# A change to a kernel

A Trainium2 kernel in raw Bass. Each change is traced through the code before it is run; then its result is given, and at the end why.

## The inputs

From the reference program:

~~~python
D_MODEL = 1024
BATCH = 1
SEQ = 256
DEPTH = 2
N_HEADS_ATTN = 8
HEAD_DIM = 64
N_KV_GROUPS = 2
HEADS_PER_GROUP = N_HEADS_ATTN // N_KV_GROUPS
D_ATTN = N_HEADS_ATTN * HEAD_DIM
D_KV = N_KV_GROUPS * HEAD_DIM
D_CONV = D_MODEL - D_ATTN
CONV_WIDTH = 3
CMP_BLOCK = 32
CMP_STRIDE = 16
CMP_OVERLAP = CMP_BLOCK // CMP_STRIDE
CMP_HIDDEN = 256
SEL_BLOCK = 64
SEL_RATIO = SEL_BLOCK // CMP_STRIDE
N_SELECT = 16
WINDOW = 512
Q_BLOCK = 128
ROPE_THETA = 500000.0
ROPE_DIM = HEAD_DIM // 4
D_FF = 2816
N_GATES = 3 * N_HEADS_ATTN
D_IN_PROJ = D_ATTN + 6 * D_KV + N_GATES + 3 * D_CONV
EPS = 1e-6
NEG_INF = -1e30
FORCE_SCORE = 1e9
MAX_POS_OFFSET = 1024
SCALE = 1.0 / math.sqrt(HEAD_DIM)
DEPTH_2 = 1
GRID_W = 64
CTX_LEN = 256
N_MOD = 6
F_GROUPS = 8
F_GROUP_DIM = 128
F_WIDTH = F_GROUPS * F_GROUP_DIM
D_INNER = 2 * D_MODEL
N_HEADS = D_INNER // HEAD_DIM
N_GROUPS = 4
HEADS_PER_GROUP_2 = N_HEADS // N_GROUPS
D_STATE = 128
BC_WIDTH = N_GROUPS * D_STATE
CONV_K = 5
CHUNK = 128
def setup_inputs(seed=0):
    out = dict(first_inputs(seed))
    for name, value in second_inputs(seed + 1).items():
        if name != "x":
            out[name + "_2"] = value
    return out
def setup_inputs(seed=0):
    import zlib
    import numpy as np
    out = dict(_drawn_inputs(seed))
    spreads = {}
    factors = {'cmp_pe_k': 8.0,
     'cmp_pe_v': 3.398,
     'ctx_2': 8.0,
     'c_ctx_2': 6.061,
     'b_mod_2': 3.707,
     'norm1_w_2': 7.136,
     'norm2_w_2': 3.548,
     'conv_b_2': 8.0,
     'd_skip_2': 64.0,
     'ssd_norm_w_2': 8.0,
     'b_router_2': 8.0,
     'b_gate_up_2': 8.0,
     'b_down_2': 42.027}
    for name, (base, spread) in spreads.items():
        noise = np.random.default_rng([zlib.crc32(name.encode()), seed]).standard_normal(out[name].shape)
        drawn = base * np.exp(spread * noise) if base else spread * noise
        out[name] = __import__('jax').numpy.asarray(drawn.astype(out[name].dtype))
    for name, factor in factors.items():
        out[name] = (out[name] * factor).astype(out[name].dtype)
    return out
~~~

## The kernel

This version passes the check below. Parts that the changes do not touch are left out, as marked.

~~~python
import numpy as np
import concourse.bass as bass
from concourse import mybir
F32 = mybir.dt.float32
F32R = mybir.dt.float32r
I32 = mybir.dt.int32
U32 = mybir.dt.uint32
ALU = mybir.AluOpType
ACT = mybir.ActivationFunctionType
AX = mybir.AxisListType
P = 128
SEQ = 256
MT = SEQ // P
D = 1024
KD = D // P
# ... lines 16 to 18 left out
CHUNK = 4096
RING = 3
HALF = CHUNK // 2
# ... lines 22 to 28 left out
CMP_BLOCK, CMP_STRIDE, CMP_HIDDEN = 32, 16, 256
N_CMP = SEQ // CMP_STRIDE - 1
NCP = 16
# ... lines 32 to 34 left out
assert FF_TAIL == 256 and KF == 22
WORK = 23456
# ... lines 37 to 42 left out
N_EXP, TOP_K = 32, 4
# ... lines 44 to 48 left out
N_SLOTS, GROUP = 8, 4
SHARED = {name: sem for sem, names in {
# ... lines 51 to 54 left out
    "second_act": "conv_silu tap_first cx_hi acs_hi turn_out softplus d_exp h0 cbT dec_exp z_out z_silu gate AB_odd uT_hi y_hi hx_hi g_out mix_hi masks",
    "second_pe": "conv_mm conv_turned cumsum acs_turned state_c cb seg state off diag z_mm four_t four_d g_spread y_turned mix_turned",
    "router_pe": "logits_T logits counts W_turned shift_mm",
    "router_act": "top_exp WT",
# ... lines 59 to 61 left out
class Signals:
# ... lines 63 to 70 left out
    def up(self, name, *key):
        step = 16 if name.startswith("dma_") else 1
        sem = self.sem(name)
        count = self.n[SHARED.get(name, name)] = self.n[SHARED.get(name, name)] + step
        if key:
            assert (name, key) not in self.marks, (name, key)
            self.marks[name, key] = count
        return sem, step
    def at(self, name, *key, back=0):
        sem, n = self.sem(name), self.known.get((name, key), 1)
# ... lines 81 to 100 left out
    def after_loop(self, name, key, turns):
        return self.sem(name), (turns - 1) * self.known.get(("per turn", name), 0) + self.known.get((name, key), 1)
def view(t, off, *dims):
    n = int(np.prod(dims))
    a = t[:, off:off + n]
    if len(dims) == 1:
        return a
    names = "abcd"[:len(dims)]
    return a.rearrange(f"p ({' '.join(names)}) -> p {' '.join(names)}", **dict(zip(names, dims)))
# ... lines 110 to 117 left out
def constants():
# ... lines 119 to 122 left out
    end = np.arange(NCP) * CMP_STRIDE + CMP_BLOCK - 1
    ok = (end[None, None, :] <= (i[:, None] + P * np.arange(MT)[None, :])[:, :, None]) & (np.arange(NCP) < N_CMP)
# ... lines 125 to 131 left out
def constants_2():
# ... lines 133 to 143 left out
    c["slot"] = np.tile(i[None, :], (P, 1))
    c["row_of"] = (i[:, None] % N_EXP == np.arange(N_EXP + 1)[None, :] % N_EXP).astype(np.float32)
# ... lines 146 to 155 left out
    at, off = {}, 0
    for k, v in c.items():
        at[k] = (off, v.shape[1])
        off += v.shape[1]
    return at, np.concatenate([v.astype(np.float32) for v in c.values()], axis=1)
# ... lines 161 to 170 left out
for _n, _w in (("norm1", 8), ("norm2", 8), ("ssd_norm", 16), ("conv_w", 32 * 6), ("dt_bias", 64), ("a_log", 64),
               ("d_skip", 32), ("w_router", KD * N_EXP), ("b_router", N_EXP)):
# ... lines 173 to 177 left out
        self.h, self.k, self.width, self.chunk, self.j, self.buf, self.after = h, k, width, chunk, j, buf, after
class Chunk:
    def __init__(self, c, src, kt, width, slot, before):
        self.c, self.src, self.kt, self.width, self.slot, self.before, self.halves = c, src, kt, width, slot, before, []
        self.j0 = 0
class Kernel:
    def __init__(self, nc, t, known):
        self.nc, self.t = nc, t
        self.s = Signals(nc, known)
        self.stat = self.sb("stat", [P, 64])
        self.rope = self.sb("rope", [P, 2, MT, ROPE_HALF])
        ring_f, ring_r = self.both("ring", RING * CHUNK)
        self.ring = [ring_f[:, i * CHUNK:(i + 1) * CHUNK] for i in range(RING)]
        self.ring_lo = [ring_r[:, i * CHUNK:(i + 1) * CHUNK] for i in range(RING)]
# ... lines 192 to 205 stand in the diff
        self.stat_i = self.sb("stat_i", [P, 1], I32)[:, :]
        self.ident = self.const("ident")
        self.causal_r = self.work_r[:, WORK - 432:WORK - 176]
        self.plan_stream()
    def sb(self, name, shape, dt=F32):
        return self.nc.alloc_sbuf_tensor(name, shape, dt)
    def both(self, name, floats):
        at = self.nc.sbuf_base
        f = self.sb(name, [P, floats])
        assert self.nc.sbuf_base == at + 4 * floats
        return f, self.nc.alloc_sbuf_tensor_at(name + "_r", [P, floats], F32R, offset=at)
    def const(self, name):
        off, n = self.cat[name]
        return self.consts[:, off:off + n]
    def plan_stream(self):
# ... lines 221 to 224 left out
        for layer in range(DEPTH):
            for part in range(3):
# ... lines 227 to 232 left out
                for c in range(N_DOWN):
                    n = min(4, KF - 4 * c)
                    self.add_chunk(t["stream1"][layer, at + 2 * N_GU + 1 + c, :, 0:n * D], n, D, True)
        n_mod = N_MOD * D // 512
# ... lines 237 to 242 left out
        for i, c in enumerate((bf_c, bb_c, *x_c, bf_c, cf_c, bb_c, cb_c, *x_c)):
# ... lines 244 to 252 left out
        for c in (n_mod + 23, n_mod + 24, *range(n_mod + 19, n_mod + 23), n_mod + 25, n_mod + 26):
            self.add_chunk(t["stream2"][c], 4, D, True)
        self.raw = [chunk for chunk in self.chunks if not chunk.halves]
        self.pe_raw = self.pe_half = self.act_half = self.dve_half = 0
    def plan_mixer(self, own, mod):
        for c, w in enumerate((512, 512, Z_COLS - 1024, 512, 512)):
# ... lines 259 to 263 left out
        for c in range(6):
            self.add_chunk(mod[c], KD, 512, False)
            if c == 3:
                u_part = self.add_chunk(own[9], 4, D, True)
                self.used[u_part.c] = u_part.c + 2.5
        self.add_chunk(own[8], 4, D, True)
    def add_chunk(self, src, kt, width, split, by_column=False):
        slot = min(range(self.n_slots), key=lambda i: self.used[self.in_slot[i].c] if self.in_slot[i] else (i - 1) % RING - RING)
        chunk = self.in_slot[slot] = Chunk(len(self.chunks), src, kt, width, slot, self.in_slot[slot])
        self.used[chunk.c] = chunk.c
        self.chunks.append(chunk)
        if split:
            n = 2 if kt * width > HALF else 1
            for j in range(n):
                h, buf = len(self.halves), min(range(self.n_hi), key=lambda b: self.hi_user[b][0])
# ... lines 279 to 284 left out
    def sp_stream(self):
        sp, up = self.nc.sync, self.s.up
        for ch in self.chunks:
            for j in range(0 if ch.halves else -(-ch.kt * ch.width // HALF)):
                if ch.before:
                    sp.wait_ge(*self.free_at(ch.before, ch.j0 + j))
                cols = slice(j * HALF, min((j + 1) * HALF, ch.kt * ch.width))
                to = slice(ch.j0 * HALF + cols.start, ch.j0 * HALF + cols.stop)
                sp.dma_start(self.ring[ch.slot][:, to], ch.src[:, cols]).then_inc(
                    *up(f"dma_ring{ch.slot}_{ch.j0 + j}", ch.c))
            for half in ch.halves:
# ... lines 296 to 298 left out
                if half.h:
                    sp.dma_start(self.ring[ch.slot][:, half.j * HALF:half.j * HALF + n],
                                 ch.src[:, half.j * n:(half.j + 1) * n]).then_inc(*up(f"dma_ring{ch.slot}_{half.j}", ch.c))
# ... lines 302 to 307 left out
    def part(self, half, ring):
        return ring[half.chunk.slot][:, half.j * HALF:half.j * HALF + half.k * half.width]
    def act_split(self, n=1):
        act, at, up = self.nc.scalar, self.s.at, self.s.up
        for half in self.halves[self.act_half:self.act_half + n]:
            if half.h == 0:
                act.wait_ge(*at("dma_first_half", 0))
            else:
                act.wait_ge(*at(f"dma_ring{half.chunk.slot}_{half.j}", half.chunk.c))
# ... lines 317 to 322 left out
        dve, at, up = self.nc.vector, self.s.at, self.s.up
# ... lines 324 to 332 left out
        pool, at, up = self.nc.gpsimd, self.s.at, self.s.up
# ... lines 334 to 338 left out
    def pe_take(self, wait=True):
# ... lines 340 to 347 left out
    def pe_take_raw(self):
        chunk = self.raw[self.pe_raw]
        self.pe_raw += 1
        for j in range(-(-chunk.kt * chunk.width // HALF)):
            self.nc.tensor.wait_ge(*self.s.at(f"dma_ring{chunk.slot}_{chunk.j0 + j}", chunk.c))
        return chunk, view(self.ring[chunk.slot], chunk.j0 * HALF, chunk.kt, chunk.width)
    def matmul3(self, out, a, a_at, w, w_at, start, stop):
        for n, (x, y) in enumerate(((0, 0), (0, 1), (1, 0))):
# ... lines 356 to 358 left out
        pe, at, up = self.nc.tensor, self.s.at, self.s.up
# ... lines 360 to 374 left out
    def pe_first(self, st, banks):
        pe, at, up = self.nc.tensor, self.s.at, self.s.up
        parts = [self.pe_take(wait=False) for j in range(2)]
        first, second = self.tiles_in
        for m in self.tiles_in:
            for j, (half, w) in enumerate(parts):
# ... lines 381 to 398 left out
        pe, at, up = self.nc.tensor, self.s.at, self.s.up
# ... lines 400 to 417 left out
    def pe_last(self, actT, k0, st, part_ready, inside=None):
        pe, at, up = self.nc.tensor, self.s.at, self.s.up
        parts = [self.pe_take(wait=False) for j in range(2)]
# ... lines 421 to 425 left out
        for i, (j, k, m) in enumerate(order):
            half, w = parts[j]
# ... lines 428 to 443 left out
    def act_rstd(self, st, src, width, col):
        act, at, up = self.nc.scalar, self.s.at, self.s.up
        for m in range(MT):
            if m:
                act.wait_ge(*at("sum_sq", st, m - 1))
            act.activation(self.squares[:, 0:width], src[:, m, :], ACT.Square, scale=width ** -0.5,
                           accum_out=self.stat[:, col + m:col + m + 1]).then_inc(*up("sum_sq", st, m))
    def pool_rstd(self, st, col):
        pool, at, up = self.nc.gpsimd, self.s.at, self.s.up
# ... lines 453 to 458 left out
        pool, at, up = self.nc.gpsimd, self.s.at, self.s.up
# ... lines 460 to 465 left out
        act, at, up = self.nc.scalar, self.s.at, self.s.up
# ... lines 467 to 470 left out
        dve, at, up = self.nc.vector, self.s.at, self.s.up
# ... lines 472 to 475 left out
        pe, at, up = self.nc.tensor, self.s.at, self.s.up
# ... lines 477 to 488 left out
        act, at, up = self.nc.scalar, self.s.at, self.s.up
# ... lines 490 to 501 left out
        dve, at, up = self.nc.vector, self.s.at, self.s.up
# ... lines 503 to 516 left out
        pe, at, up = self.nc.tensor, self.s.at, self.s.up
# ... lines 518 to 523 left out
        act, at, up = self.nc.scalar, self.s.at, self.s.up
# ... lines 525 to 529 left out
    def dve_turn_x(self, st, gain, m, h):
        dve, at, up = self.nc.vector, self.s.at, self.s.up
        dve.wait_ge(*at("turn_hi", st, m, h))
        for k in range(4):
            to = (slice(None), 4 * h + k, slice(m * P, (m + 1) * P))
            i = dve.scalar_tensor_tensor(self.xT[1][to], self.bank[4 + 2 * m + h][:, k * P:(k + 1) * P],
                                         gain[:, 4 * h + k:4 * h + k + 1], self.xT[0][to].bitcast(F32),
                                         ALU.mult, ALU.subtract)
        i.then_inc(*up("turn_lo", st, m, h))
    def act_joint(self, st, done, scale):
        act, at, up = self.nc.scalar, self.s.at, self.s.up
        first = self.tiles[0]
        for m in self.tiles:
            act.wait_ge(*(at("first_tile", st) if m == first else at(*done)))
            for h in range(2):
                if m != first or h:
                    act.wait_ge(*self.s.last("post_sq"))
                act.activation(self.squares[:, 0:512], self.bank[2 * m + h][:, :], ACT.Square, scale=D ** -0.5 / scale,
# ... lines 548 to 554 left out
        pool, at, up = self.nc.gpsimd, self.s.at, self.s.up
# ... lines 556 to 562 left out
        dve, at, up = self.nc.vector, self.s.at, self.s.up
# ... lines 564 to 582 left out
        self.squares = view(self.work, 0, D)
# ... lines 584 to 595 left out
        at = self.layer * N_LAYER_COLS + LAYER_COLS[name][0]
# ... lines 597 to 604 left out
    def pe_ffn(self, st):
        pe, at, up = self.nc.tensor, self.s.at, self.s.up
# ... lines 607 to 635 left out
        for m in range(MT):
            pe.wait_ge(*at("silu", st, i - 1, m))
# ... lines 638 to 642 left out
    def act_ffn(self, st):
        act, at, up = self.nc.scalar, self.s.at, self.s.up
# ... lines 645 to 662 left out
        for i in range(N_GU + 1):
# ... lines 664 to 669 left out
            for m in range(MT):
                act.activation(self.sig[i % 2][:, m, 0:width], self.bank[self.gate_banks(i)[m]][:, 0:width], ACT.Silu,
                               scale=self.stat[:, m:m + 1]).then_inc(*up("silu", st, i, m))
# ... lines 673 to 698 left out
    def dve_ffn(self, st):
        dve, at, up = self.nc.vector, self.s.at, self.s.up
# ... lines 701 to 719 left out
        for i in range(N_GU + 1):
# ... lines 721 to 726 left out
            for m in range(MT):
                up_part = (self.bank[self.up_banks(i)[m]][:, :] if i < N_GU
                           else self.bank[self.gate_banks(i)[m]][:, width:2 * width])
                dve.wait_ge(*at("silu", st, i, m))
# ... lines 731 to 755 left out
        self.before, self.gain, self.next = before, self.gain_of(pre), following
# ... lines 757 to 763 left out
        act, at, up = self.nc.scalar, self.s.at, self.s.up
# ... lines 765 to 771 left out
        for which in range(2):
# ... lines 773 to 776 left out
        dve, at, up, last = self.nc.vector, self.s.at, self.s.up, self.s.last
# ... lines 778 to 791 left out
        for which, quarter in ((0, 0.25), (1, 0.0)):
# ... lines 793 to 808 left out
    def dve_rotate(self, dst, src, m, nh, tmp, key):
        dve, up, last = self.nc.vector, self.s.up, self.s.last
# ... lines 811 to 817 left out
        dve.tensor_tensor(dst[:, :, ROPE_HALF:2 * ROPE_HALF], t[2], t[3], ALU.add).then_inc(*up("rotated", *key))
        dve.wait_ge(*last("rotated"))
    def mixer_views(self):
        at = [0]
        def take(*dims):
            v = view(self.work, at[0], *dims)
            at[0] += int(np.prod(dims))
            return v
        self.squares = take(D)
# ... lines 827 to 844 left out
        at[0] = scratch
# ... lines 846 to 855 left out
        pool, at, up = self.nc.gpsimd, self.s.at, self.s.up
# ... lines 857 to 877 left out
    def pe_turned(self, srcs, b, name, *key):
        for i, src in enumerate(srcs):
            for m in range(MT):
                tr = self.nc.tensor.transpose(self.bank[b][:, i * SEQ + m * P:i * SEQ + (m + 1) * P], src(m), self.ident)
        tr.then_inc(*self.s.up(name, *key))
    def pe_scores(self, st, i):
        pe, at, up, bank = self.nc.tensor, self.s.at, self.s.up, self.bank
# ... lines 885 to 901 left out
        pe, at, up, bank = self.nc.tensor, self.s.at, self.s.up, self.bank
# ... lines 903 to 915 left out
        pe, at, up = self.nc.tensor, self.s.at, self.s.up
# ... lines 917 to 928 left out
        pe, at, up, bank, ident = self.nc.tensor, self.s.at, self.s.up, self.bank, self.ident
# ... lines 930 to 986 left out
        pe, at, up = self.nc.tensor, self.s.at, self.s.up
# ... lines 988 to 1000 left out
        pe, up = self.nc.tensor, self.s.up
# ... lines 1002 to 1008 left out
        pe, at = self.nc.tensor, self.s.at
# ... lines 1010 to 1014 left out
        pe, at, up = self.nc.tensor, self.s.at, self.s.up
# ... lines 1016 to 1024 left out
        pe, at, up = self.nc.tensor, self.s.at, self.s.up
# ... lines 1026 to 1037 left out
        pe, at, up, bank = self.nc.tensor, self.s.at, self.s.up, self.bank
# ... lines 1039 to 1051 left out
        pe, at, up = self.nc.tensor, self.s.at, self.s.up
# ... lines 1053 to 1059 left out
        pe, at, up, bank = self.nc.tensor, self.s.at, self.s.up, self.bank
# ... lines 1061 to 1071 left out
        pe, at, up, bank = self.nc.tensor, self.s.at, self.s.up, self.bank
# ... lines 1073 to 1083 left out
        pe, at, up = self.nc.tensor, self.s.at, self.s.up
# ... lines 1085 to 1091 left out
        pe, at, up = self.nc.tensor, self.s.at, self.s.up
# ... lines 1093 to 1097 left out
        pe, at, up, bank = self.nc.tensor, self.s.at, self.s.up, self.bank
# ... lines 1099 to 1112 left out
        pe, at, up, bank = self.nc.tensor, self.s.at, self.s.up, self.bank
# ... lines 1114 to 1123 left out
        dve, at, up = self.nc.vector, self.s.at, self.s.up
# ... lines 1125 to 1130 left out
        dve, at, up = self.nc.vector, self.s.at, self.s.up
# ... lines 1132 to 1141 left out
        act, at, up = self.nc.scalar, self.s.at, self.s.up
# ... lines 1143 to 1155 left out
        act, up = self.nc.scalar, self.s.up
# ... lines 1157 to 1159 left out
        act, at = self.nc.scalar, self.s.at
# ... lines 1161 to 1166 left out
        act, at, up = self.nc.scalar, self.s.at, self.s.up
# ... lines 1168 to 1172 left out
        act, at, up, bank = self.nc.scalar, self.s.at, self.s.up, self.bank
# ... lines 1174 to 1247 left out
        act, at, up = self.nc.scalar, self.s.at, self.s.up
# ... lines 1249 to 1253 left out
        act, at, up = self.nc.scalar, self.s.at, self.s.up
# ... lines 1255 to 1260 left out
    def dve_turn_o(self, st, m):
        dve, at, up = self.nc.vector, self.s.at, self.s.up
        dve.wait_ge(*at("turn_hi", (st, "o"), m))
        for k in range(4):
            to = (slice(None), k, slice(m * P, (m + 1) * P))
# ... lines 1266 to 1269 left out
        dve, at, up = self.nc.vector, self.s.at, self.s.up
# ... lines 1271 to 1274 left out
        act, at, up = self.nc.scalar, self.s.at, self.s.up
# ... lines 1276 to 1284 left out
        dve, at, up = self.nc.vector, self.s.at, self.s.up
# ... lines 1286 to 1294 left out
        dve, at, up = self.nc.vector, self.s.at, self.s.up
# ... lines 1296 to 1304 left out
        dve, at, up, last = self.nc.vector, self.s.at, self.s.up, self.s.last
# ... lines 1306 to 1323 left out
        dve, at, up = self.nc.vector, self.s.at, self.s.up
# ... lines 1325 to 1332 left out
        dve, at, up, last, bank = self.nc.vector, self.s.at, self.s.up, self.s.last, self.bank
# ... lines 1334 to 1425 left out
        dve, at, up = self.nc.vector, self.s.at, self.s.up
# ... lines 1427 to 1432 left out
        dve, at, up = self.nc.vector, self.s.at, self.s.up
# ... lines 1434 to 1438 left out
        dve, at, up, last, att = self.nc.vector, self.s.at, self.s.up, self.s.last, self.att
# ... lines 1440 to 1454 left out
        dve, at, up, last, att = self.nc.vector, self.s.at, self.s.up, self.s.last, self.att
# ... lines 1456 to 1471 left out
        pool, at, up, last = self.nc.gpsimd, self.s.at, self.s.up, self.s.last
# ... lines 1473 to 1483 left out
        dve, at, up = self.nc.vector, self.s.at, self.s.up
# ... lines 1485 to 1489 left out
        self.before, self.next = before, following
# ... lines 1491 to 1507 left out
        at = -(-(1024 + n2 + N_COLS_2) // 32) * 32
# ... lines 1509 to 1517 left out
        self.src = [w(14336, KD, SEQ), view(self.ring[2], 0, KD, SEQ)]
# ... lines 1519 to 1567 left out
        pool, up, t = self.nc.gpsimd, self.s.up, self.t
# ... lines 1569 to 1573 left out
        act, at, up = self.nc.scalar, self.s.at, self.s.up
# ... lines 1575 to 1578 left out
        for src, dst in ((self.ident, self.ident_r), (self.con["neg_f"], self.neg_r[0]), (self.con["neg_b"], self.neg_r[1]),
                         (self.con["group_of"], self.group_r)):
# ... lines 1581 to 1583 left out
        dve, at, up = self.nc.vector, self.s.at, self.s.up
# ... lines 1585 to 1709 left out
    def dve_conv(self, n):
# ... lines 1711 to 1714 left out
        for tap in (0, 1, 3, 4):
            s = tap - 2
            to = acc[:, max(0, -s):SEQ - max(0, s)]
# ... lines 1718 to 2094 left out
    def pe_gates(self, c):
        free = [("z_out", 5, m) for m in range(MT)] if c == 0 else [("dec_exp", 15, m) for m in range(MT)] if c == 1 else \
            [("gate", c - 2, m) for m in range(MT)]
        self.gate_done2[c] = self.pe_wide(self.hx, (2 * (c % 2), 2 * (c % 2) + 1), free)
    def pe_dense(self):
# ... lines 2100 to 2115 left out
        for i, part in enumerate((2, 5)):
# ... lines 2117 to 2133 left out
        for c in (2, 3):
            for m in range(MT):
                pe.wait_ge(*at("gate", c, m))
# ... lines 2137 to 2180 left out
    def act_gate(self, c):
        act, at, up = self.nc.scalar, self.s.at, self.s.up
        act.wait_ge(*at(*self.gate_done2[c]))
        for m in range(MT):
            act.activation(self.gates2[c // 2][:, m, (c % 2) * 512:(c % 2 + 1) * 512], self.bank[2 * (c % 2) + m][:, :],
                           ACT.Sigmoid).then_inc(*up("gate", c, m))
# ... lines 2187 to 2190 left out
    def act_y_squares(self, m):
        act, at, up = self.nc.scalar, self.s.at, self.s.up
        act.wait_ge(*at("z_mul", m))
        for j in range(2):
            act.wait_ge(*self.s.last("sum_sq"))
            act.activation(self.squares[:, 0:D], self.y[:, m, j * D:(j + 1) * D], ACT.Square, scale=D_INNER ** -0.5,
                           accum_out=self.stat[:, 20 + 2 * m + j:21 + 2 * m + j]).then_inc(*up("sum_sq", "y", m, j))
    def act_dense(self):
# ... lines 2199 to 2214 left out
        for i, (part, dst) in enumerate(((2, self.g1), (5, self.g2))):
# ... lines 2216 to 2245 left out
    def dve_dense(self):
# ... lines 2247 to 2276 left out
        dve.wait_ge(*at("gate", 3, 1))
# ... lines 2278 to 2291 left out
        def turned_lo(m, h):
            dve.wait_ge(*at("mix_hi", m, h))
            to = (slice(None), slice(4 * h, 4 * h + 4), slice(m * P, (m + 1) * P))
            dve.tensor_tensor(self.mixT[1][to], bank[4 + 2 * m + h][:, :].rearrange("p (k n) -> p k n", k=4),
                              self.mixT[0][to].bitcast(F32), ALU.subtract).then_inc(*up("mix_lo", m, h))
# ... lines 2297 to 2338 left out
    def dve_second(self):
        self.dve_projections()
        for u in range(16):
            self.dve_unit(u)
        self.dve_dense()
    def pool_second(self):
        self.pool_projections()
        self.pool_dense()
    def second(self, before):
        self.before = before
        self.conv_half, self.piece_done = {}, {}
        self.gate_done2 = {}
        self.pool_second()
        self.pe_second()
        self.act_second()
        self.dve_second()
    def moe_views(self):
        at = [self.base]
        slot5 = WORK - CHUNK - 256
        def take(*dims):
            v = view(self.work, at[0], *dims)
            at[0] += int(np.prod(dims))
            assert at[0] <= slot5, at[0]
            return v
# ... lines 2363 to 2372 stand in the diff
        assert at[0] == 9728
        self.xg, self.a, self.aT, self.yb = take(KD, SLOTS), take(512), take(4, 2, SLOTS), take(512)
        self.Pm, self.PW, self.PT = take(MT, SLOTS), take(MT, 2 * SLOTS), take(MT * P)
        self.col_half, self.sel = take(2 * SLOTS), view(self.work_r, at[0], 2 * SLOTS)
        at[0] += 2 * SLOTS
# ... lines 2378 to 2384 stand in the diff
        self.idx_u = take(MT, 8).bitcast(U32)
        self.g2_rows = take(512)
    def bias_rows(self, m, h):
        return slice(64 * h + 32 * m, 64 * h + 32 * m + 32)
    def pool_router(self):
        pool, at, up, t = self.nc.gpsimd, self.s.at, self.s.up, self.t
        pool.wait_ge(*at("mix_turned", 1, 1))
        gate_up = t["b_gate_up"].rearrange("e (a h n) -> e a h n", a=2, h=2)
        for h in range(2):
            for part in range(2):
                rows = slice(64 * h + 32 * part, 64 * h + 32 * part + 32)
                pool.dma_start(self.bias[rows], gate_up[:, :, h]).then_inc(*up("dma_bias", h, part))
        for m in range(MT):
            for h in range(2):
                pool.dma_start(self.b_down[self.bias_rows(m, h), :], t["b_down"][:, h * 512:(h + 1) * 512]).then_inc(
# ... lines 2400 to 2413 left out
    def pe_shift(self):
# ... lines 2415 to 2417 left out
        for k in range(KD):
            mm = pe.matmul(self.bank[4][:, 0:N_EXP], self.mod_T[:, 3, k, 0:1].broadcast_to([P, P]), w_r[:, k, :],
                           start=(k == 0), stop=(k == KD - 1))
        mm.then_inc(*up("shift_mm", 0))
    def dve_shift(self):
        dve, at, up = self.nc.vector, self.s.at, self.s.up
        dve.wait_ge(*at("shift_mm", 0))
        dve.tensor_tensor(self.shifted, self.bank[4][:, 0:N_EXP], self.col2["b_router"], ALU.add).then_inc(*up("shifted", 0))
# ... lines 2426 to 2428 left out
    def pe_router(self):
# ... lines 2430 to 2448 left out
        pe.wait_ge(*at("route", "by_group"))
        for m in range(MT):
            mm = pe.matmul(bank[1][:, m * N_EXP:(m + 1) * N_EXP], self.by_group[:, m * P:(m + 1) * P],
                           self.con["row_of"][:, 0:N_EXP], start=True, stop=True)
# ... lines 2453 to 2463 left out
    def pe_b_down(self):
# ... lines 2465 to 2470 left out
        pe.wait_ge(*at("WT", 0))
# ... lines 2472 to 2484 left out
    def act_router(self):
# ... lines 2486 to 2492 left out
        for m in range(MT):
# ... lines 2494 to 2496 left out
            act.activation(self.squares, self.x[:, m, :], ACT.Square, scale=D ** -0.5,
                           accum_out=self.stat[:, m:m + 1]).then_inc(*up("sum_sq", "h2", m))
        for m in range(MT):
            act.wait_ge(*at("rstd", "h2", m))
            act.activation(self.xs[:, m, :], self.x[:, m, :], ACT.Identity,
                           scale=self.stat[:, m:m + 1]).then_inc(*up("scaled", "h2", m))
        act.wait_ge(*at("route", "top"))
        for m in range(MT):
            act.activation(self.ew[:, m, 0:TOP_K], self.top[:, m, 0:TOP_K], ACT.Exp, bias=self.sums[:, m:m + 1],
                           accum_out=self.sums[:, 2 + m:3 + m]).then_inc(*up("top_exp", m))
    def act_b_down(self):
        act, at, up = self.nc.scalar, self.s.at, self.s.up
        act.wait_ge(*at("W_turned", 0))
        act.copy(self.WT, self.bank[2][:, 0:P]).then_inc(*up("WT", 0))
    def dve_router(self):
# ... lines 2512 to 2521 left out
        dve.tensor_copy(self.by_group, bank[0][:, 0:SEQ]).then_inc(*up("route", "by_group"))
        dve.wait_ge(*at("logits", 0))
        for m in range(MT):
            dve.wait_ge(*at("rstd", "h2", m))
            dve.scalar_tensor_tensor(logits[:, m, :], bank[1][:, m * N_EXP:(m + 1) * N_EXP], self.stat[:, m:m + 1],
# ... lines 2527 to 2537 left out
        experts = self.con["slot"][:, 0:N_EXP].unsqueeze(1).unsqueeze(1).broadcast_to([P, MT, TOP_K, N_EXP])
        dve.tensor_tensor(eq, experts, spread(idx_f[:, :, 0:TOP_K], 3, N_EXP), ALU.is_equal).then_inc(*up("route"))
# ... lines 2540 to 2546 left out
        dve.scalar_tensor_tensor(rank[:, :, 0:N_EXP], bank[2][:, 0:64].rearrange("p (m n) -> p m n", m=MT), 1.0, M, ALU.add,
# ... lines 2548 to 2550 left out
        dve.tensor_tensor(ew[:, :, 0:TOP_K], ew[:, :, 0:TOP_K], spread(sums[:, 4:6], 2, TOP_K), ALU.mult).then_inc(*up("route"))
        dve.wait_ge(*last("route"))
        dve.tensor_tensor(self.W4, eq, spread(ew[:, :, 0:TOP_K], 3, N_EXP), ALU.mult).then_inc(*up("route"))
        dve.wait_ge(*last("route"))
        dve.tensor_reduce(W, self.W4.rearrange("p m k n -> p m n k"), AX.X, ALU.add).then_inc(*up("route", "W"))
# ... lines 2556 to 2561 left out
        dve.tensor_scalar(weight[:, :, 0:N_EXP], W, 1.0 / 1.702, None, ALU.mult).then_inc(*up("route"))
        dve.wait_ge(*last("route"))
        for r in range(1, ROUNDS):
            dve.tensor_scalar(self.over[:, r:r + 1], sums[:, 6:7], r * SLOTS + 0.5, 1.0 if r == 1 else 0.0, ALU.is_gt,
                              ALU.add).then_inc(*up("route"))
        dve.wait_ge(*last("route"))
        dve.tensor_reduce(sums[:, 7:8], self.over[:, 1:ROUNDS], AX.X, ALU.add).then_inc(*up("route"))
        dve.wait_ge(*last("route"))
        dve.tensor_copy(self.stat_i, sums[:, 7:8]).then_inc(*up("route", "rounds"))
    def dve_rounds(self):
        dve, up, last = self.nc.vector, self.s.up, self.s.last
        for r in range(1, ROUNDS):
            cols = slice(r * N_EXP, (r + 1) * N_EXP)
            dve.tensor_scalar(self.rank[:, :, cols], self.rank[:, :, 0:N_EXP], -float(r * SLOTS), None,
                              ALU.add).then_inc(*up("route"))
            dve.tensor_copy(self.weight[:, :, cols], self.weight[:, :, 0:N_EXP]).then_inc(*up("route"))
        dve.wait_ge(*last("route"))
    def slot_of(self, e, q):
# ... lines 2580 to 2594 stand in the diff
            self.nc.sync.wait_ge(*self.s.at(f"used_w{slot}", use - 1))
            self.sp_chunk(c, slot, "first", use)
    def sp_turn(self, first):
        last_use = 6 * GROUP // N_SLOTS - 1
        for c in range(6 * GROUP):
            use, slot = divmod(c, N_SLOTS)
            self.nc.sync.wait_ge(*(self.s.at(f"used_w{slot}", use - 1, back=-1) if use else
                                   self.s.at(f"used_w{slot}", last_use)))
            self.sp_chunk(first + c, slot, "next", use)
    def pe_gather(self, key, ks=range(KD)):
        pe, up, bank = self.nc.tensor, self.s.up, self.bank
        for k in ks:
            for m in range(MT):
                mm = pe.matmul(bank[k // 4][:, k * SLOTS:(k + 1) * SLOTS], self.xs[:, m, k * P:(k + 1) * P], self.Pm[:, m, :],
                               start=(m == 0), stop=(m == MT - 1))
            if k % 4 == 3:
                mm.then_inc(*up("gathered", *key, k // 4))
    def act_gather(self, key):
        act, at, up = self.nc.scalar, self.s.at, self.s.up
        act.wait_ge(*at("gathered", *key, 0))
# ... lines 2615 to 2617 left out
        i.then_inc(*up("xg_left", *key))
    def dve_gather(self, key):
        dve, at, up = self.nc.vector, self.s.at, self.s.up
        dve.wait_ge(*at("gathered", *key, 1))
# ... lines 2622 to 2624 left out
        i.then_inc(*up("xg_right", *key))
    def dve_choose(self, column, key):
        for m in range(MT):
            i = self.nc.vector.tensor_scalar(self.Pm[:, m, :], self.con["slot"][:, 1:SLOTS + 1], self.rank[:, m, column], None,
                                             ALU.is_equal)
        i.then_inc(*self.s.up("Pm", *key))
    def dve_weigh(self, e, column, key):
        dve, up = self.nc.vector, self.s.up
        slot2 = spread(self.con["slot"][:, 1:SLOTS + 1], 1, 2)
# ... lines 2634 to 2636 left out
        dve.tensor_scalar(self.sel, self.col_half, self.con["row_of"][:, e], None, ALU.mult).then_inc(*up("PW", *key))
# ... lines 2638 to 2644 left out
    def pe_pair(self, q, par, bank, lhsT, k0, start, stop):
        slot, use = self.slot_of(par, q)
        self.nc.tensor.wait_ge(*self.s.at(f"dma_w{slot}", "next", use, back=1))
        w = self.w_tiles(slot)
# ... lines 2649 to 2652 left out
        mm.then_inc(*self.s.up(f"used_w{slot}", use))
    def before_it(self, par, name, *key):
        return self.s.at(name, *key, par - 1) if par else self.s.at(name, *key, GROUP - 1, back=1)
# ... lines 2656 to 2686 left out
    def act_expert(self, par):
# ... lines 2688 to 2691 left out
        act.activation(self.silu, self.gate, ACT.Silu, scale=1.702).then_inc(*up("swish", par))
# ... lines 2693 to 2695 left out
    def dve_expert(self, par, e, column):
# ... lines 2697 to 2699 left out
        dve.tensor_scalar(self.gate, bank[0][:, :], 7.0, None, ALU.min).then_inc(*up("gate_min", par))
# ... lines 2701 to 2704 left out
        dve.scalar_tensor_tensor(self.a, self.a, 1.0, self.silu, ALU.add, ALU.mult).then_inc(*up("a", par))
# ... lines 2706 to 2708 left out
        slot, use = self.slot_of(par, 5)
        dve.wait_ge(*at(f"used_w{slot}", use))
# ... lines 2711 to 2760 left out
    def experts(self):
# ... lines 2762 to 2766 left out
        turns = N_EXP // GROUP
        with nc.Fori(0, rounds, engines=workers) as r:
            with nc.Fori(0, turns, engines=workers) as i:
                s.loop(r * turns + i)
                for par in range(GROUP):
                    self.pe_expert(par)
                    self.act_expert(par)
                    self.dve_expert(par, i * GROUP + par, r * N_EXP + i * GROUP + par)
# ... lines 2775 to 2781 left out
    def pool_end(self):
        pool, at, up, t = self.nc.gpsimd, self.s.at, self.s.up, self.t
        pool.wait_ge(*at("x_new", "second", 1, 1))
        pool.dma_start(self.row[:, :], t["final_norm"].partition_broadcast(P)).then_inc(*up("dma_row", "end"))
    def pe_end(self):
        pe, after, up = self.nc.tensor, self.s.after_loop, self.s.up
        turns = pe.value_load(self.stat_i[0:1, 0:1], min_val=1, max_val=ROUNDS) * (N_EXP // GROUP)
        pe.wait_ge(*self.s.at("b_gained", 0))
        for m in range(MT):
            for h in range(2):
                rows = self.bias_rows(m, h)
                pe.matmul(self.bank[4 + 2 * m + h][:, :], self.WT[rows, :], self.b_down[rows, :], start=False, stop=False)
# ... lines 2794 to 2801 left out
    def act_end(self):
        act, at, up = self.nc.scalar, self.s.at, self.s.up
        for m in range(MT):
            act.wait_ge(*at("last_scattered", m))
            for h in range(2):
                if m or h:
                    act.wait_ge(*self.s.last("sum_sq"))
                act.activation(self.squares[:, 0:512], self.bank[4 + 2 * m + h][:, :], ACT.Square, scale=D ** -0.5,
                               accum_out=self.stat[:, 8 + 2 * m + h:9 + 2 * m + h]).then_inc(*up("sum_sq", "end", m, h))
    def dve_end(self):
        dve, at, up = self.nc.vector, self.s.at, self.s.up
        dve.wait_ge(*at("dma_row", "end"))
        for m in range(MT):
            r = self.stat[:, 12 + m:13 + m]
            dve.wait_ge(*at("rstd", "end", m))
            for h in range(2):
                cols = slice(h * 512, (h + 1) * 512)
                dve.scalar_tensor_tensor(self.end[:, m, cols], self.bank[4 + 2 * m + h][:, :], r, self.row[:, cols],
                                         ALU.mult, ALU.mult).then_inc(*up("final", m, h))
    def pool_end_rstd(self):
        pool, at, up = self.nc.gpsimd, self.s.at, self.s.up
        for m in range(MT):
            sq, r = self.stat[:, 8 + 2 * m:10 + 2 * m], self.stat[:, 12 + m:13 + m]
            pool.wait_ge(*at("sum_sq", "end", m, 1))
            pool.tensor_scalar(r, sq[:, 0:1], sq[:, 1:2], EPS, ALU.add, ALU.add).then_inc(*up("mean_sq", "end", m))
            pool.wait_ge(*at("mean_sq", "end", m))
            pool.tensor_tensor(r, r, self.stat[:, 62:63], ALU.pow).then_inc(*up("rstd", "end", m))
    def sp_end(self):
        sp, at, up, t = self.nc.sync, self.s.at, self.s.up, self.t
        for m in range(MT):
            for h in range(2):
                cols = slice(h * 512, (h + 1) * 512)
                sp.wait_ge(*at("final", m, h))
                sp.dma_start(t["out"][m * P:(m + 1) * P, cols], self.end[:, m, cols]).then_inc(*up("dma_out", m, h))
        sp.wait_ge(*at("dma_out", MT - 1, 1))
    def begin(self):
        sp, pool, act, dve, pe = self.nc.sync, self.nc.gpsimd, self.nc.scalar, self.nc.vector, self.nc.tensor
        at, up, t = self.s.at, self.s.up, self.t
        pos_i = view(self.work, WORK - 256, MT).bitcast(I32)
        sp.dma_start(self.ring[self.chunks[0].slot][:, 0:HALF], self.chunks[0].src[:, 0:HALF]).then_inc(*up("dma_first_half", 0))
# ... lines 2842 to 2852 left out
    def build(self):
# ... lines 2854 to 2858 left out
        for i, st in enumerate(stages):
# ... lines 2860 to 2863 left out
        for i, st in enumerate(stages):
# ... lines 2865 to 2890 left out
def put(dst, *parts):
    n = 0
    for a in parts:
        dst[:, n:n + a.shape[1]] = a
        n += a.shape[1]
def ffn_stream(dst, wg, wu, wd):
# ... lines 2897 to 2900 left out
    for h, w in enumerate((wg, wu)):
        tail[:, :, h * FF_TAIL:(h + 1) * FF_TAIL] = ktiles(w, 512 * N_GU, D_FF).reshape(P, KD, FF_TAIL)
    for c in range(N_DOWN):
        put(dst[2 * N_GU + 1 + c], ktiles(wd[512 * c:512 * (c + 1)], 0, D))
def per_partition(v):
    return v.reshape(-1, P).T
def lay_out_1(i):
    n_ffn = 2 * N_GU + 1 + N_DOWN
    stream = np.zeros((DEPTH, N_LAYER_CHUNKS, P, CHUNK), np.float32)
    cols = np.zeros((DEPTH, P, N_LAYER_COLS), np.float32)
    for l in range(DEPTH):
# ... lines 2912 to 2915 left out
        for c, (a, b) in enumerate(((0, 512), (512, 1024), (1024, 1304), (1816, 2328), (2328, 2840), (1304, 1816))):
# ... lines 2917 to 2919 left out
        for c in range(2):
            put(s[n_ffn + 8 + c], ktiles(i["w_out"][l][512 * c:512 * (c + 1)], 0, D))
        w2k = i["cmp_w2_k"][l].reshape(2, P, DK).transpose(1, 0, 2)
        parts = {"ffn1_pre": per_partition(i["ffn1_norm_pre"][l]), "mix_pre": per_partition(i["mix_norm_pre"][l]),
# ... lines 2924 to 2928 left out
        for k, (a, n) in LAYER_COLS.items():
            cols[l, :, a:a + n] = parts[k]
# ... lines 2931 to 2938 left out
def lay_out_2(i):
# ... lines 2940 to 2942 left out
    stream = np.zeros((12 + 4 + 1 + 4 + 10 + 8, P, CHUNK), np.float32)
# ... lines 2944 to 2949 left out
    spans += [(a, a + 512) for a in range(OFF_Z, OFF_GS + D, 512)]
    for s_n, (a, b) in enumerate(spans):
# ... lines 2952 to 2956 left out
    for name in ("w_ssd_out_2", "w_four_out_2", "w_o_2"):
        for c in range(i[name].shape[1] // 512):
            put(stream[n], ktiles(i[name][0][512 * c:512 * (c + 1)], 0, D))
            n += 1
    assert n == len(stream)
# ... lines 2962 to 2964 left out
    parts = {"norm1": per_partition(i["norm1_w_2"][0]), "norm2": per_partition(i["norm2_w_2"][0]),
             "ssd_norm": per_partition(i["ssd_norm_w_2"][0]), "conv_w": conv, "dt_bias": on_all(i["dt_bias_2"][0]),
             "a_log": on_all(i["a_log_2"][0]), "d_skip": on_all(i["d_skip_2"][0]),
             "w_router": ktiles(i["w_router_2"][0], 0, N_EXP), "b_router": on_all(i["b_router_2"][0])}
    cols = np.zeros((P, N_COLS_2), np.float32)
    for k, (a, m) in COLS_2.items():
        cols[:, a:a + m] = parts[k]
    stream3 = np.zeros((N_EXP * 6, P, CHUNK), np.float32)
# ... lines 2973 to 3005 left out
~~~

## The check

Each version is built for the chip and then run in the instruction-level simulator with its race detector on. The run must end, and the outputs must be finite and agree with the reference within bounds. A version can fail by a data race, a semaphore race, a deadlock, NaN or inf, wrong values, a read of memory that it has not written, or a refusal by the build. The simulator fills memory that was never written with NaN and refuses most reads of bytes that still belong to an earlier tile.

## Change 1, to the kernel above

~~~diff
--- before.py
+++ after.py
@@ -192,14 +192,17 @@
         self.split_f, split_r = self.both("split", N_HI * HALF)
         self.split = [split_r[:, i * HALF:(i + 1) * HALF] for i in range(N_HI)]
         self.bank = [nc.alloc_psum_tensor(f"bank{i}", [P, 512], F32) for i in range(8)]
-        self.x = self.sb("x", [P, MT, D])
         self.xf, self.xr = self.both("xT", 2 * KD * SEQ)
         self.xT = [view(self.xr, j * KD * SEQ, KD, SEQ) for j in range(2)]
         self.row = self.sb("row", [P, D])
         self.cat, arr = packed(constants())
         self.consts = self.sb("consts", [P, -(-arr.shape[1] // LINE) * LINE])[:, 0:arr.shape[1]]
         self.cols = self.sb("cols", [P, D])
+        x_at = self.nc.sbuf_base
+        self.x = self.sb("x", [P, MT, D])
+        assert self.nc.sbuf_base == x_at + 4 * MT * D
         self.work, self.work_r = self.both("work", WORK)
+        self.x_slot = self.nc.alloc_sbuf_tensor_at("x_slot", [P, CHUNK], F32, offset=x_at)
         self.smalls, self.cs = self.sb("smalls", [P, 64]), self.sb("cs", [P, KD, 32])
         self.mod_T = self.sb("mod_T", [P, N_MOD, KD, 2])
         self.mod_chunk = {}
@@ -2363,10 +2366,9 @@
         self.slots = [*self.ring, self.split_f[:, 0:CHUNK], self.split_f[:, CHUNK:2 * CHUNK],
                       self.work[:, slot5:slot5 + CHUNK]]
         self.h2T = view(self.work, 9728, KD, SEQ)
-        x, end = self.x[:, :, :].rearrange("p m d -> p (m d)"), view(self.work, 14336, MT * D)
-        self.slots = [[slot] for slot in self.slots] + [[self.xf[:, 0:CHUNK]], [x, end]]
+        self.slots = [*self.slots, self.xf[:, 0:CHUNK], self.x_slot[:, :]]
         ew = ROUNDS * N_EXP + 1
-        self.xs, self.squares, self.gate, self.silu = take(MT, D), take(D), take(512), take(512)
+        self.end, self.squares, self.gate, self.silu = take(MT, D), take(D), take(512), take(512)
         assert at[0] == 7168
         at[0] += 2 * D
         self.b_down = take(512)
@@ -2378,7 +2380,7 @@
         self.rank, self.weight = take(MT, ew), take(MT, ew)
         assert at[0] <= 13632
         at[0] = 14336
-        self.end, self.WT, self.W4, self.by_group = take(MT, D), take(P), take(MT, TOP_K, N_EXP), take(SEQ)
+        self.xs, self.WT, self.W4, self.by_group = take(MT, D), take(P), take(MT, TOP_K, N_EXP), take(SEQ)
         self.M, self.W, self.eq = take(MT, N_EXP), take(MT, N_EXP), take(MT, TOP_K, N_EXP)
         self.top, self.idx_f, self.ew = take(MT, 8), take(MT, 8), take(MT, 8)
         self.sums, self.over, self.logits = take(8), take(4), take(MT, N_EXP)
@@ -2580,15 +2582,11 @@
         use, slot = divmod(6 * e + q, N_SLOTS)
         return slot, use
     def w_tiles(self, slot):
-        parts = self.slots[slot]
-        n = 4 // len(parts)
-        return [v.rearrange("p (k n) -> p k n", k=n)[:, k, :] for v in parts for k in range(n)]
+        v = self.slots[slot].rearrange("p (k n) -> p k n", k=4)
+        return [v[:, k, :] for k in range(4)]
     def sp_chunk(self, at_chunk, slot, key, use):
-        src, parts = self.t["stream3"], self.slots[slot]
-        for j, to in enumerate(parts):
-            from_ = src[at_chunk, :, j * HALF:(j + 1) * HALF] if len(parts) > 1 else src[at_chunk]
-            mark = (key, use) if j == len(parts) - 1 else ()
-            self.nc.sync.dma_start(to, from_).then_inc(*self.s.up(f"dma_w{slot}", *mark))
+        self.nc.sync.dma_start(self.slots[slot], self.t["stream3"][at_chunk]).then_inc(
+            *self.s.up(f"dma_w{slot}", key, use))
     def sp_first_turn(self):
         for c in range(N_SLOTS, 6 * GROUP):
             use, slot = divmod(c, N_SLOTS)
~~~

### Trace

1. Hunks in order. (a) `self.x` moves from before `xT` to just before `work`. An assert checks that it ends at `x_at + 4 * MT * D`, and `x_slot` is a new [P, 4096] F32 alias at `x_at`. (b) In `moe_views`, slot 6 becomes a bare view and slot 7 becomes `self.x_slot[:, :]` instead of `[x, end]`. The first `take(MT, D)` is now `end`. (c) The view at work 14336 is now `xs`, no longer `end`. (d) `w_tiles` cuts one view into 4 tiles of 1024. (e) `sp_chunk` issues one DMA per chunk, always with the mark `(key, use)`.

2. Space. `x` is only moved: 2 * 1024 * 4 = 8192 bytes per partition in either place. `x_slot` is an alias made by `alloc_sbuf_tensor_at`, the call that `both` uses for its F32R twin. That call sits after `work`, with an end at `x_at` + 16384, below the end of `work`. Whether it moves `sbuf_base` is builder behaviour that the printed lines do not show, and the forecast does not rest on it. The two asserts, the one on `x_at` and the one inside `both("work", WORK)`, make `x` and `work` adjacent if alignment adds nothing; 8192 is a multiple of 32, so no padding is due after `x`.

3. Extent of slot 7. 4096 floats from `x_at` are 2048 of `x` and then work[0:2048]. Previously slot 7 was `x` plus work[14336:16384]. The bytes work[0:2048] are therefore newly written by every load of slot 7.

4. Semaphore counts for slot 7. Before, each chunk raised `dma_w7` twice, 32 in all, with the mark on the second. Now it is raised once, by 16, with a mark. `pe_pair` waits with `at(f"dma_w{slot}", "next", use, back=1)`, taken from the recorded marks and the per-turn count. Could a stale count of 32 remain? The counts come from `up`, which is called once per chunk, so they follow. The full 16 means that all data landed, as the Trainium skill states on DMA semaphores. With one DMA per use the wait covers both halves. This closes.

5. Tiles. A 4096-float slot with k=4 gives four [P, 1024] tiles. The old two-part slot gave n = 2 per part, again four tiles of 1024, in the same order: source columns 0:2048 and then 2048:4096. The DMA is [P, 4096] F32 on both sides, and every partition has one contiguous run. For slot 7 the tiles 0 and 1 lie in `x` and the tiles 2 and 3 in work[0:2048]. This closes.

6. Where does `moe_views` begin? `take(MT, D), take(D), take(512), take(512)` takes 2048 + 1024 + 512 + 512 = 4096, and `assert at[0] == 7168` follows. So `self.base` is 3072. `end` is work[3072:5120], `squares` is 5120:6144, `gate` 6144:6656 and `silu` 6656:7168. Slot 7 ends at work 2048, so it touches none of these takes. Everything it hits in `work` lies below `self.base`.

7. `end` at 3072:5120. It is written by `dve_end` and read by `sp_end` after `final`. It no longer shares bytes with slot 7, and the old tenant `xs` was last read by the gathers. The last gathers precede the last scatter, which reaches `dve_end` through `last_scattered`, `sum_sq` and `rstd`. This closes.

8. `xs` at 14336:16384. It is written by the `act.activation(self.xs[:, m, :], ...)` of the router and read by `pe_gather` in every turn. `WT` begins at 16384 and `slot5` is 23456 - 4096 - 256 = 19104, so neither overlaps it. `rank` and `weight` end by 13632. No weight slot covers it now. The second stage places `self.src = [w(14336, KD, SEQ), ...]` in what seems to be the same range; its last readers are in left-out lines, so that order stays unproved here.

9. What lives in work[0:3072]? A printed line of the second stage reads `at = -(-(1024 + n2 + N_COLS_2) // 32) * 32`. It reserves 1024 floats, the n2 columns of `constants_2` and the `N_COLS_2` columns. `N_COLS_2` is 8 + 8 + 16 + 192 + 64 + 64 + 32 + 256 + 32 = 672. If this `at` is the base of 3072, n2 lies between 1345 and 1376. That would agree with a table holding `slot` (128), `row_of` (33), the masks `neg_f` and `neg_b`, `group_of` and more. The assignment of `self.base` is left out, so whether this `at` is the base stays open.

10. Can work[0:2048] be free of constants? The 1024 other floats fit the `squares` at work 0 of the earlier stages (`self.squares = view(self.work, 0, D)`). The constants and columns then begin at 1024. Whatever the order of the three parts, at most 1024 of the 2048 floats that slot 7 covers belong to the non-table part. So about 1024 columns of `con` or `col2` are overwritten by expert weights.

11. Are those columns still needed? `dve_choose` reads `self.con["slot"][:, 1:SLOTS + 1]`, and `dve_weigh` reads `con["slot"]` and `self.con["row_of"][:, e]`, for every expert. The router reads `row_of` on PE, and `slot` on DVE in `experts = self.con["slot"][:, 0:N_EXP]`. `dve_shift` reads `col2["b_router"]`. With the order scratch, `con`, `col2`, the survivors are the columns behind the first 1024 of `con` and `col2` together. `slot` and `row_of` survive only if 1024 columns of other constants precede them. The left-out lines of `constants_2` decide that; some entries may also follow them.

12. Are the loads ordered against such reads? In the loop `sp_turn` waits for `used_w7`, an increment of the PE matmul that read the slot. Nothing there names a DVE read of `con`. The DVE reads wait for no `dma_w7` either. Unless PE's own waits on DVE order them, a load of slot 7 and a DVE read of a covered constant are therefore unordered. The first load of slot 7 is in left-out code. No hunk adds a wait for the last reader of work[0:2048], and the old wait could only concern `x` and work 14336.

13. Meaning of the swap. Exchanging `xs` and `end` would suit a layout in which the first `take` lies directly behind `x`, so that slot 7 would share bytes with `end`. Step 6 shows that the first take starts 3072 floats later. The bytes that the slot really shares are those of the constants in step 10.

14. Weighing. Counts, tiles, legality and the new places of `end` close. The riskiest new access is the DMA into work[0:2048], over the space reserved for `constants_2` and the columns, with no wait for their readers. An unordered DMA write against a DVE or PE read would be met before the wrong values that follow. The left-out offsets could still spare every live constant, which leaves a real chance of a pass. The forecast is a data race.

Verdict before the run: it fails with a data race (chance of passing: 36 in 100).

### Result

The version failed with a data race.

~~~text
RaceCondition: Single-core race (core 0)
WRITE(x_slot_53) without proper synchronization with prior op READ(work) which is PE instruction #7681, but this WRITE is only synchronized with PE instructions through #7678. The current op is SDMA packets on HWDGE queue of SP (qSPDynamicHW) engines 0,1,2,3,4,5,6,7,8,9,10,11,12,13,14,15 (#271 on engine 0).
Prior Instruction I-14196 :  PE Matmult out=[dt.float32@bank3_set:[[512, 128], [1, 64]]] in=[dt.float32@work_set+17024:[[23456, 128], [1, 64]], dt.float32@work_set+1680:[[23456, 128], [1, 128]]] start_tensor_calc=True stop_tensor_calc=True tile_size=(128, 128) tile_position=(0, 0)  update:S[router_pe]++1
Current Instruction I-14298 :  SP DMACopy wait:S[scaled]>=2 out=[dt.float32@x_slot_53_set:[[4096, 128], [1, 4096]]] in=[dt.float32@in_stream3_set+3670016:[[4096, 128], [1, 4096]]] queue=qSPDynamicHW mode=Copy oob_is_err=True cce_op=AluOpType.bypass single_packet=False ant_dge_precooked=True  update:S[dma_w7]+=16
~~~

## Trying a fix

Step 14 found it: chunk 7 (`3670016` / 524288) writes `x_slot`, whose work[0:2048] half covers work+1680, the table operand of PE #7681, while the write is ordered after PE only through #7678. The slot needs 4096 dead floats: work[3072:7168], with `gate` and `silu` moved into `x`.

~~~diff
--- before.py
+++ after.py
@@ -199,9 +199,6 @@
         self.consts = self.sb("consts", [P, -(-arr.shape[1] // LINE) * LINE])[:, 0:arr.shape[1]]
         self.cols = self.sb("cols", [P, D])
-        x_at = self.nc.sbuf_base
         self.x = self.sb("x", [P, MT, D])
-        assert self.nc.sbuf_base == x_at + 4 * MT * D
         self.work, self.work_r = self.both("work", WORK)
-        self.x_slot = self.nc.alloc_sbuf_tensor_at("x_slot", [P, CHUNK], F32, offset=x_at)
         self.smalls, self.cs = self.sb("smalls", [P, 64]), self.sb("cs", [P, KD, 32])
         self.mod_T = self.sb("mod_T", [P, N_MOD, KD, 2])
@@ -2367,7 +2364,9 @@
                       self.work[:, slot5:slot5 + CHUNK]]
         self.h2T = view(self.work, 9728, KD, SEQ)
-        self.slots = [*self.slots, self.xf[:, 0:CHUNK], self.x_slot[:, :]]
+        self.slots = [*self.slots, self.xf[:, 0:CHUNK], view(self.work, self.base, CHUNK)]
         ew = ROUNDS * N_EXP + 1
-        self.end, self.squares, self.gate, self.silu = take(MT, D), take(D), take(512), take(512)
+        self.end, self.squares = take(MT, D), take(D)
+        self.gate, self.silu = self.x[:, 0, 0:512], self.x[:, 0, 512:D]
+        at[0] += D
         assert at[0] == 7168
         at[0] += 2 * D
~~~

Slot 7 leaves the constants and keeps one DMA per chunk. The router writes `squares` before `scaled`; `end` and the last squares follow `last_scattered`. `gate` and `silu` enter `x` only after the expert matmuls, by when `x` is dead. No space or count is added. The risk is a left-out reader of work[6144:7168], previously untouched until the first expert, or a left-out use of `squares` in the loop. Both seem less likely than a pass. Chance of passing: 77 in 100.

The patched version passed the check.

The pass confirms that slot 7 off the constants is enough; the patched version was not run on a chip. It cures the fault by layout, with no wait added. It gives up the `x_slot` alias and the slot over `x`, so the move of `x` serves nothing now; one DMA per chunk stays. That work[6144:7168] was dead and `squares` unused in the loop was guessed from left-out lines. No hunk was tested alone.

## Why change 1 failed

The deciding rule comes from the message: a write needs order with every earlier read of its bytes. Before the change only the layout protected the constants. Slot 7 was `x` plus work[14336:16384], and no load of it touched work[0:2048].

A chip could be harmed too (not run). The DMA can replace the matrix with expert weights before or during the matmul, since engines meet only through semaphores.

The trace in hindsight. Steps 3, 9 and 10 decided it. Step 12 looked mainly at DVE reads in the expert loop, while the reported pair is the first load of slot 7 against a PE read before the loop; steps 11 and 14 did allow a PE read. Steps 9 to 11 rested on the left-out base and constant order, and step 12 on the left-out first load. That the operand at work+1680 is a matrix of the constants table is inferred from that layout: the message proves only that the PE reads those bytes. Whether `slot` and `row_of` were also covered stays open. In the step 8 doubt, no race was reported between the new `xs` writes and the readers of `self.src`, and the patched version, which keeps `xs` at 14336, passed.

To carry over. When a buffer's slot is widened by aliasing past its end, work out which bytes of the neighbouring tensor it now covers. Then check that every load is ordered after the earlier reads and writes of those bytes, the first load included, and that nothing still needs their old contents afterwards. Constants count too.
